# A change to a kernel

A Trainium2 kernel in Tile. Each change is traced through the code before it is run; then its result is given, and at the end why.

## The inputs

From the reference program:

~~~python
D_MODEL = 1024
BATCH = 1
SEQ = 512
DEPTH = 1
CHUNK = 64
Q_BLOCK = 128
D_A = D_MODEL // 2
N_A = 64
H_A = D_A // N_A
LORA_W = max(32, int(round(1.8 * D_A ** 0.5 / 32)) * 32)
LORA_A = max(32, int(round(1.8 * D_A ** 0.5 / 32)) * 32)
LORA_G = max(32, int(round(0.6 * D_A ** 0.8 / 32)) * 32)
LNX_EPS = 64e-5
D_B = D_MODEL // 2
HD_B = 64
H_B = D_B // HD_B
D_FF = ((8 * D_MODEL // 3 + 255) // 256) * 256
RMS_EPS = 1e-6
SHIFT_COLS = 3 * D_A + LORA_W + LORA_A + LORA_G
FOX_COLS = 3 * D_B + H_B
IN_COLS = SHIFT_COLS + FOX_COLS + 2 * D_MODEL
kernel_name = "rwkv7_fox_gated_macaron_block"
_drawn_inputs = setup_inputs
def setup_inputs(seed: int = 0) -> dict:
    key = jax.random.key(seed)
    ks = jax.random.split(key, 28)
    L = DEPTH
    f32 = jnp.float32
    def nrm(k, shape, scale):
        return jax.random.normal(k, shape, f32) * scale
    def gain(k, shape):
        return 1.0 + 0.05 * jax.random.normal(k, shape, f32)
    return {
        "x": nrm(ks[0], (BATCH, SEQ, D_MODEL), 1.0),
        "ffn1_norm": gain(ks[1], (L, D_MODEL)),
        "ffn1_w1": nrm(ks[2], (L, D_MODEL, D_FF), D_MODEL ** -0.5),
        "ffn1_w3": nrm(ks[3], (L, D_MODEL, D_FF), D_MODEL ** -0.5),
        "ffn1_w2": nrm(ks[4], (L, D_FF, D_MODEL), D_FF ** -0.5),
        "mix_norm": gain(ks[5], (L, D_MODEL)),
        "w_in": nrm(ks[6], (L, D_MODEL, IN_COLS), D_MODEL ** -0.5),
        "shift_mu": jax.random.uniform(ks[7], (L, SHIFT_COLS), f32),
        "rwkv_w0": jax.random.uniform(ks[8], (L, D_A), f32, -6.5, -1.5),
        "rwkv_w_up": nrm(ks[9], (L, LORA_W, D_A), 0.5 * LORA_W ** -0.5),
        "rwkv_a0": nrm(ks[10], (L, D_A), 0.1),
        "rwkv_a_up": nrm(ks[11], (L, LORA_A, D_A), LORA_A ** -0.5),
        "rwkv_g_up": nrm(ks[12], (L, LORA_G, D_A), LORA_G ** -0.5),
        "rwkv_k_k": 0.85 + 0.05 * jax.random.normal(ks[13], (L, D_A), f32),
        "rwkv_k_a": gain(ks[14], (L, D_A)),
        "rwkv_r_k": nrm(ks[15], (L, H_A, N_A), 0.1),
        "rwkv_lnx_g": gain(ks[16], (L, D_A)),
        "rwkv_lnx_b": nrm(ks[17], (L, D_A), 0.02),
        "rwkv_proj": nrm(ks[18], (L, D_A, D_MODEL), D_A ** -0.5),
        "fox_f_bias": 2.0 + 0.5 * jax.random.normal(ks[19], (L, H_B), f32),
        "fox_q_norm": gain(ks[20], (L, HD_B)),
        "fox_k_norm": gain(ks[21], (L, HD_B)),
        "fox_proj": nrm(ks[22], (L, D_B, D_MODEL), D_B ** -0.5),
        "w_out": nrm(ks[23], (L, D_MODEL, D_MODEL), D_MODEL ** -0.5),
        "ffn2_norm": gain(ks[24], (L, D_MODEL)),
        "ffn2_w1": nrm(ks[25], (L, D_MODEL, D_FF), D_MODEL ** -0.5),
        "ffn2_w3": nrm(ks[26], (L, D_MODEL, D_FF), D_MODEL ** -0.5),
        "ffn2_w2": nrm(ks[27], (L, D_FF, D_MODEL), D_FF ** -0.5),
        "final_norm": gain(jax.random.fold_in(key, 99), (D_MODEL,)),
    }
def setup_inputs(seed=0):
    import zlib
    import numpy as np
    out = dict(_drawn_inputs(seed))
    spreads = {}
    factors = {'rwkv_w_up': 8.0,
     'rwkv_a0': 5.371,
     'rwkv_k_k': 4.188,
     'rwkv_k_a': 3.855,
     'rwkv_lnx_g': 4.191,
     'rwkv_lnx_b': 8.0,
     'fox_q_norm': 7.86,
     'fox_k_norm': 8.0,
     'ffn2_norm': 3.047}
    for name, (base, spread) in spreads.items():
        noise = np.random.default_rng([zlib.crc32(name.encode()), seed]).standard_normal(out[name].shape)
        drawn = base * np.exp(spread * noise) if base else spread * noise
        out[name] = __import__('jax').numpy.asarray(drawn.astype(out[name].dtype))
    for name, factor in factors.items():
        out[name] = (out[name] * factor).astype(out[name].dtype)
    return out
~~~

## The kernel

This version passes the check below. Parts that the changes do not touch are left out, as marked.

~~~python
import math
from contextlib import ExitStack
import concourse.bass as bass
import concourse.tile as tile
from concourse import mybir
from concourse.masks import make_identity
from concourse._compat import with_exitstack
F32 = mybir.dt.float32
F32R = mybir.dt.float32r
BF16 = mybir.dt.bfloat16
AF = mybir.ActivationFunctionType
ALU = mybir.AluOpType
# ... lines 13 to 15 left out
P = 128
T = 512
D = 1024
KD = D // P
# ... lines 20 to 22 left out
NP = DA // P
# ... lines 24 to 49 left out
):
    nc = tc.nc
    class Queued:
        def __init__(q, eng, on=True):
            q.eng, q.last, q.on = eng, None, on
        def __getattr__(q, name):
            do = getattr(q.eng, name)
            def call(*a, **kw):
                with tc.issue_after(q.last.ins) if q.last else ExitStack():
                    q.last = do(*a, **kw)
                return q.last
# ... lines 61 to 63 left out
    def written(on):
        for e in (dve, act, pe):
            e.on, e.last = on, None
    cp = ctx.enter_context(tc.tile_pool(name="cp", bufs=1))
    xp = ctx.enter_context(tc.tile_pool(name="xp", bufs=1))
    wp = ctx.enter_context(tc.tile_pool(name="wp", bufs=2))
    tp = ctx.enter_context(tc.tile_pool(name="tp", bufs=4))
# ... lines 71 to 77 left out
    def tmp(name, shape=(P, T), dt=F32, tag="t", **kw):
        return tp.tile(list(shape), dt, tag=tag, name=name, **kw)
# ... lines 80 to 103 left out
        raw = wp.tile([P, kt, n], F32, tag="raw", name="raw", bufs=3)
# ... lines 105 to 108 left out
    def split_w(raw, kt, n, eng=None, hi_eng=None):
        hi = wp.tile([P, kt, n], F32R, tag="whi", name="whi", bufs=2)
        lo = wp.tile([P, kt, n], F32R, tag="wlo", name="wlo", bufs=2)
        (hi_eng or act).copy(hi[:], raw[:])
# ... lines 113 to 116 left out
    def mm3(ps, whi, wlo, xhi, xlo, first, last, onto=False):
        pe.matmul(ps, whi, xhi, start=first, stop=False, skip_group_check=onto)
        pe.matmul(ps, whi, xlo, start=False, stop=False, skip_group_check=onto)
        return pe.matmul(ps, wlo, xhi, start=False, stop=last, skip_group_check=onto)
# ... lines 121 to 124 left out
    def exact(ps, mat, src):
        hi, lo = tmp("shi", dt=F32R), tmp("slo", dt=F32R)
        act.copy(hi[:], src)
# ... lines 128 to 130 left out
    def split(dst_hi, dst_lo, src, hi_eng="act"):
        cast = act.copy(dst_hi, src) if hi_eng == "act" else dve.tensor_copy(dst_hi, src)
# ... lines 133 to 148 left out
    class Norm:
# ... lines 150 to 153 left out
        def scale(s, c, eng=None, src=None):
            g = pc(s.gain + c)
            src = xT[c][:] if src is None else src
            hi, lo = pair("h", c, s.place), pair("l", c, s.place)
            if eng is act:
                high = act.activation(hi[:], src, AF.Copy, scale=g)
            else:
                high = dve.tensor_scalar(hi[:], src, g, None, op0=ALU.mult)
            low = dve.scalar_tensor_tensor(lo[:], src, g, hi[:].bitcast(F32),
                                           op0=ALU.mult, op1=ALU.subtract)
            s.hi[c], s.lo[c] = hi, lo
            return high, low
        def square(s, c, eng=None, src=None):
            src = xT[c][:] if src is None else src
            if s.n == 0:
                s.acc = xp.tile([P, T], F32, tag="acc", name="acc", bufs=2)
                act.activation(s.acc[:], src, AF.Square)
            else:
                sq = tmp("sq")
                act.activation(sq[:], src, AF.Square)
                if s.n < KD - 1:
                    s.tail = (eng or pool).tensor_tensor(s.acc[:], s.acc[:], sq[:], op=ALU.add)
                else:
                    s.last = sq
            s.n += 1
        def add(s, c):
            s.scale(c)
            s.square(c)
        def parts(s, a=act, v=dve):
            if s.last is not None:
                v.tensor_tensor(s.acc[:], s.acc[:], s.last[:], op=ALU.add)
            s.sum = tmp("shi", dt=F32R), tmp("slo", dt=F32R)
            a.copy(s.sum[0][:], s.acc[:])
            v.tensor_tensor(s.sum[1][:], s.acc[:], f32(s.sum[0][:]), op=ALU.subtract)
        def cols(s, ps, whi, wlo, m, holes=(), ks=range(KD), begin=True, end=True):
            mms = []
            for k in ks:
                with tc.issue_after(holes.pop(0).ins) if holes else ExitStack():
# ... lines 192 to 197 left out
    g1 = tmp("g1", (8, P))
# ... lines 199 to 207 left out
    with tc.tile_pool(name="x0", bufs=1) as x0:
# ... lines 209 to 212 left out
        fhi, flo = [[x0.tile([P, KD, P], F32R, name=f"fw{n}{i}") for i in range(2)] for n in ("hi", "lo")]
# ... lines 214 to 229 left out
        def x_hi(c):
            nrm.hi[c] = pair("h", c)
            from_ = xps[c][:]
            if c % 2:
                qact.activation(nrm.hi[c][:], from_, AF.Copy, scale=pc(PAR_FFN1 + c))
# ... lines 235 to 241 left out
        def x_copy(c):
            qact.copy(xT[c][:], xps[c][:])
        def w_hi(i, h):
            k = slice(*HEAD[h])
            qact.copy(fhi[i][:, k], fraw[i][:, k])
# ... lines 247 to 253 left out
        def square(c):
            if c == 0:
                nrm.acc = xp.tile([P, T], F32, tag="acc", name="acc", bufs=2)
                qact.activation(nrm.acc[:], xT[c][:], AF.Square)
            else:
                nrm.last = tmp("sq")
                qact.activation(nrm.last[:], xT[c][:], AF.Square)
        def add():
            qdve.tensor_tensor(nrm.acc[:], nrm.acc[:], nrm.last[:], op=ALU.add)
# ... lines 263 to 292 left out
        for c in range(2, KD):
# ... lines 294 to 303 left out
            elif c < 6:
                square(c - 2 if c == 2 else c - 3)
# ... lines 306 to 314 left out
        for c in range(3, KD):
            square(c)
            add()
        nrm.last = None
        raw = load_raw([(0, ffn1_w3[0][:, P:2 * P])], KD, P)
        hi, lo = [wp.tile([P, KD, P], F32R, tag=tag, name=tag, bufs=2) for tag in ("whi", "wlo")]
        qact.copy(hi[:], raw[:])
# ... lines 322 to 367 left out
    KH, TH, LO, HI = KF // 2, T // 2, slice(0, D // 2), slice(D // 2, D)
    BLOCKS, EARLY = (KF - 2) // 4, 2
    class Seven:
# ... lines 371 to 387 left out
        def four(s, g):
            with tc.issue_after(s.summed.ins):
                dve.tensor_tensor(s.lo[g][:, :, TH:], s.hi[g][:, :, 0:TH], s.e[g], op=ALU.add)
        def three(s, g):
            with tc.issue_after(s.summed.ins):
# ... lines 393 to 402 left out
        def load(s, n, g):
            r, c, more = PARTS[n]
            src = s.rows(r, g)[:, :, (LO, HI)[c]]
            if more:
                nc.gpsimd.dma_start(s.sum[g], src, accum_op=ALU.add)
            else:
                with tc.issue_after(loads[-1].ins):
                    nc.sync.dma_start(s.sum[g], src)
        def weight(s, n, g):
            split(*s.slots[g], s.sum[g])
            if n < 6:
                s.load(n + 1, g)
        def out(s, ps, b, cols, by):
            o = s.O[b][:, cols]
            s.summed = dve.scalar_tensor_tensor(o, ps, by, o, op0=ALU.mult, op1=ALU.add)
# ... lines 418 to 420 left out
        def run(s):
            tc.keep_in_program_order(act.preload_act_table_set("natural_log_exp_and_others"))
            X, Y, Z, V = s.banks
            def mm(ps, n, i, k, fresh, cols=slice(0, T)):
# ... lines 425 to 427 left out
                part = cols.stop - cols.start < T
                if part:
# ... lines 430 to 432 left out
                return mm3(ps[i][:, cols], qh, ql, wh, wl, fresh and (not part or k == 8), stop, n in (2, 4, 5) or part and ps is V or n == 6 and k > 7)
# ... lines 434 to 464 left out
            for at, k in enumerate(first_k):
# ... lines 466 to 469 left out
                s.between(at)
# ... lines 471 to 485 left out
        def between(s, at):
# ... lines 487 to 491 left out
    class Wide:
        def __init__(s, hp, kind, nrm, w1, w3, w2, quads, residual, C=None):
# ... lines 494 to 515 left out
            a1, a0 = s.chain(s.end - 1), s.chain(s.end)
            sv.sum = [*a1, *s.B, a0[0], a0[1][:, 0:1]]
# ... lines 518 to 523 left out
        def plain(s, to, src):
            with tc.issue_after(loads[-1].ins):
# ... lines 526 to 566 left out
        def spots(s):
# ... lines 568 to 570 left out
            p1, p0 = [[tmp(f"p{b}{i}")[:] for i in range(2)] for b in (1, 0)]
# ... lines 572 to 578 left out
            s.last = tuple(t.rearrange("p k t -> p (k t)").rearrange("p (k t) -> p k t", k=2) for t in s.q[4])
# ... lines 580 to 583 left out
        def part(s, n):
            (a11, a12), (a21, a22) = [[x_[:, :, t:t + TH] for x_ in s.x] for t in (0, TH)]
            (s1, s4), (s2, s5) = [[g[1][:, :, t:t + TH] for g in (s.seven.lo, s.seven.hi)] for t in (0, TH)]
            return (a11, s1, s2, a22, s4, s5, a12)[n]
        def sums(s, n):
            (a11, a12), (a21, a22) = [[x_[:, :, t:t + TH] for x_ in s.x] for t in (0, TH)]
            to = s.part(n)
            if n == 1:
                dve.tensor_tensor(to, a21, a22, op=ALU.subtract)
            elif n == 2:
                dve.tensor_tensor(to, s.part(1), a11, op=ALU.subtract)
            elif n == 4:
                dve.tensor_tensor(to, a12, s.part(2), op=ALU.add)
            elif n == 5:
                dve.scalar_tensor_tensor(to, s.part(2), -1.0, a22, op0=ALU.mult, op1=ALU.subtract)
        def cast(s, n):
            act.copy(s.q[n][0], s.part(n))
        def low(s, n):
            hi, lo = s.q[n]
            dve.tensor_tensor(lo, s.part(n), f32(hi), op=ALU.subtract)
        def turn(s, fs, half):
# ... lines 605 to 609 left out
            for f in fs:
                cols = slice(half * TH, (half + 1) * TH)
                act.copy(s.seven.hidden(2 + 4 * s.end + f)[:, cols], s.turns[f][:, cols])
        def turn_all(s, b, fs):
# ... lines 614 to 617 left out
            for f in fs:
                act.copy(s.seven.hidden(2 + 4 * b + f), s.Y[b % 2][f % 2][:])
        def finish(s, m):
# ... lines 621 to 624 left out
            def each(f, *a):
                for i in range(2):
                    f(*[t[i][:] for t in a])
# ... lines 628 to 633 left out
            def scaled(to, func):
                for i in range(2):
                    act.activation(to[i], X[i][:], func, scale=s.rc[:, i:i + 1])
# ... lines 637 to 640 left out
            elif n == 0:
                each(act.copy, p, X)
            elif n == 2:
                each(act.copy, u2, X)
                if apart:
                    each(less, u2, Y)
            elif n == 6:
                each(plus, p, V)
            elif n == 5:
                each(act.copy, u3, X)
                each(less, u3, Y)
            elif n == 3:
                each(lambda to, x_: act.activation(to, x_, AF.Silu), s.sa, X)
                each(times, u3, s.sa)
            elif n == 4:
                if apart:
                    each(plus, u2, V)
                    if b == 0:
                        s.back(1)
                else:
                    each(less, u2, Y)
                each(times, u2, p)
        def back(s, b):
            for i in range(2):
                act.copy(s.X[b][i][:], s.aside[b][i])
# ... lines 666 to 688 left out
        def root(s):
            nrm = s.nrm
            for i in range(2):
                pe.matmul(s.ssum[:], onesr[:], nrm.sum[i][:], start=i == 0, stop=i == 1)
            nrm.rstd = xp.tile([P, T], F32, tag="rstd", name="rstd")
            act.activation(nrm.rstd[:], s.ssum[:], AF.Ln, bias=epsr[:, 0:1], scale=1.0 / D)
            act.activation(nrm.rstd[:], nrm.rstd[:], AF.Exp, scale=-0.5)
            s.sa = [xp.tile([P, T], F32, tag="acc", name=f"sa{i}", bufs=2)[:] for i in range(2)]
# ... lines 697 to 702 left out
        def blocks(s, pa, pb, more):
# ... lines 704 to 719 left out
            for at, steps in more.items():
                todo[at] = tuple(todo.get(at, ())) + steps
            for m, (b, n) in enumerate(s.order):
# ... lines 723 to 726 left out
                last = m + 2 >= len(s.order)
                if last:
                    sv.slots += s.ring[2 * m % 4:2 * m % 4 + 2]
                for h in range(2):
# ... lines 731 to 759 left out
                    if not last:
# ... lines 761 to 763 left out
                    elif h == 0:
                        sv.slots.insert(2, s.last)
# ... lines 766 to 772 left out
            sv.slots.append(tuple(tmp("g5", (P, 1, T), F32R)[:] for _ in range(2)))
            sv.junk = [tmp(f"osq{i}")[:] for i in range(2)]
# ... lines 775 to 778 left out
    class Middle(Seven):
        PARTED = LO, None
        def turn(s, c, bs, ps, behind):
            with tc.issue_after(behind.ins):
                for b in bs:
                    s.turned = pe.transpose(ps[:, b * P:(b + 1) * P], s.O[b][:, c * P:(c + 1) * P], ident[:])
        def done(s, n):
            for cols, to, b0 in ((HI, sums[1], 0),) if n == 4 else ((HI, sums[1], 2), (LO, sums[0], 2)) if n == 5 else ():
                for i in range(2):
                    s.power(b0 + i, cols, to)
        def between(s, at):
            X, Y, Z, V = s.banks
            s.low = Y + X
            if at >= 3:
                c = at + 1
                s.turn(c, range(NB), Z[c % 2], s.mm)
                turned = xQ[0][:, c - 4]
                act.copy(turned, Z[c % 2][:])
                nc.gpsimd.dma_start(xsave[c], turned)
                mix.scale(c, src=turned)
# ... lines 799 to 806 left out
    def tail(s, behind):
        for c in range(4):
            s.turn(c, (1,), s.low[c], behind)
        for c in range(4):
            s.parts = mix.scale(c, act, s.low[c][:])
        with tc.issue_after(s.parts[0].ins):
            s.power(1, LO, sums[0])
    def root(rc):
        dve.tensor_tensor(rc, sums[0][:], sums[1][:], op=ALU.add)
        act.activation(rc, rc, AF.Ln, bias=epsr[:, 0:1], scale=1.0 / D)
        act.activation(rc, rc, AF.Exp, scale=-0.5)
        dg = tmp("dg")
        for b in range(NB):
            dve.tensor_scalar(dg[:, b * P:(b + 1) * P], ident[:], rc[:, b:b + 1], None, op0=ALU.mult)
        return dg
    def spread_root(dg, behind):
        ps = bank("rows", pr)
        with tc.issue_after(behind.ins):
# ... lines 825 to 827 left out
    def keep(s):
        turned = [xQ[1][:, c] for c in range(4)]
        for c in range(4):
            act.copy(turned[c], s.low[c][:])
# ... lines 832 to 836 left out
    with tc.tile_pool(name="hp", bufs=1) as hp:
# ... lines 838 to 845 left out
        pe.last, dve.last, act.last = qpe.last, qdve.last, qact.last
# ... lines 847 to 850 left out
        wide.root()
# ... lines 852 to 866 left out
    with ExitStack() as mx:
        rp = mx.enter_context(tc.tile_pool(name="rp", bufs=1))
        holes = []
        sctx = ExitStack()
        sp = sctx.enter_context(tc.tile_pool(name="sp", bufs=1))
# ... lines 872 to 886 left out
        def shifted(o, src, rows, mu):
            act.activation(o[0:rows, :], src[0:rows, :], AF.Copy, scale=omu[0:rows, mu - PAR_MU:mu - PAR_MU + 1])
# ... lines 889 to 900 left out
        with tc.issue_after(seven1.parts[0].ins), tc.issue_after(seven1.parts[1].ins):
            diag = root(rc[:])
# ... lines 903 to 918 left out
        la = rp.tile([P, T], F32, name="la", tag="la")
        lg = tmp("lg")
        lgsave = dp.tile([96, T], F32, name="lgsave")
        fz = la
        def normed(ps, rows=P):
            u = tmp("u")
# ... lines 925 to 936 left out
        act.copy(lw[q0], la[q0, :])
        act.copy(lw[q2], la[q0, :])
        dve.tensor_tensor(lw[q1], la[q0, :], f32(lw[q0]), op=ALU.subtract)
        act.copy(lx[q1], la[q1, :])
        act.copy(lx[q0], la[q1, :])
# ... lines 942 to 950 left out
        for p in range(NP):
            za.append((zslots[2 * p], zslots[2 * p + 1]))
            for i, (w_, x_, par0, o) in enumerate(((uw, lw, PAR_W0, zslots[2 * p]), (ux, lx, PAR_A0, zslots[2 * p + 1]))):
                ps = bank("pz", (pr, pf)[i])
                with tc.issue_after(spread[2 * p + i].ins):
# ... lines 956 to 962 left out
        t2 = pctx.enter_context(tc.tile_pool(name="t2", bufs=1, side="right"))
        cmask = t2.tile([P, T], F32, name="cmask")
# ... lines 965 to 974 left out
        def prep(name, p, n=T):
            if p % 2 == 0:
                return alt[name]
            t = t2.tile([P, n], F32, name=name, tag=name)
            return t[:]
        def work(name, dt=F32):
            late = name in ("kka", "rk", "bon")
            return t2.tile([P, T], dt, name=name, tag="sb" if late else "sa", bufs=3 if late else 5)
        def column(c0, p, o, mu):
            ps = bank("pk")
            mms = mix.cols(ps[:], *load_w(win(c0 + p * P), KD, P), P)
            u = t2.tile([P, T], F32, name="u", tag="u", bufs=3)
# ... lines 987 to 990 left out
        class Columns:
            def __init__(s, name, at):
                s.ps = bank(name)
                s.w = load_w(win(at), KD, P)
            def go(s, ks=range(KD), behind=()):
                s.mms = mix.cols(s.ps[:], *s.w, P, [behind] if behind else [], ks, ks[0] == 0, ks[-1] == KD - 1)
                return s.mms[-1]
        class Gate(Columns):
# ... lines 999 to 1001 left out
            def out(s):
                g = xp.tile([P, T], F32, tag="acc", name="gs", bufs=2)
                if s.m < NP:
                    dve.tensor_tensor(g[:], s.ps[:], mix.rstd[:], op=ALU.mult)
                else:
                    act.copy(g[:], s.ps[:])
                nc.gpsimd.dma_start(gsave[s.m], g[:])
        def plain_gate(m):
            gate = Gate(m)
            gate.go()
            gate.out()
            return gate.mms
        after = []
        def step(p):
            if p % 3 == 0:
                k, r = spare[2], spare[3]
            else:
                k, r = [t2.tile([P, T], F32, name=f"{n}{p}")[:] for n in "kr"]
# ... lines 1020 to 1025 left out
            act.activation(kk[:], k[:], AF.Copy, scale=pc(PAR_KK + p))
# ... lines 1027 to 1031 left out
            act.activation(t[:], a[:], AF.Identity, bias=nka[:, p:p + 1], scale=pc(PAR_KA + p))
            dve.scalar_tensor_tensor(k[:], t[:], 1.0, k[:], op0=ALU.add, op1=ALU.mult)
            with tc.issue_after(after[-1].ins) if after else ExitStack():
# ... lines 1035 to 1038 left out
            with tc.issue_after(logs.ins):
                act.activation(Pi[:], cz[:], AF.Exp, scale=DEC)
                act.activation(Pp[:, :, 1:C + 1], ch(cz), AF.Exp, scale=-DEC)
# ... lines 1042 to 1045 left out
            with tc.issue_after(mms[2].ins):
# ... lines 1047 to 1050 left out
            with tc.issue_after(logs.ins):
                act.activation(rn[:], rn[:], AF.Ln, bias=tiny[:, 0:1])
            act.activation(rn[:], rn[:], AF.Exp, scale=-0.5)
# ... lines 1054 to 1061 left out
            for q in range(2):
                s = slice(q * 64, (q + 1) * 64)
                dve.tensor_tensor(G[p][q][s, :, 1, :], ch(r)[s], Pp[s, :, 1:C + 1], op=ALU.mult)
            column(2 * DA, p, v, 8)
            mms = plain_gate(p)
            gps = [pr.tile([P, 8, 2, C], F32, tag="b", name="gp") for _ in range(2)]
            for a_ in range(2):
                with tc.issue_after(mms[5].ins):
                    for c in range(8):
                        for q in range(2):
                            g = (a_ + q) % 2
                            s = slice(q * 64, (q + 1) * 64)
                            o = slice((1 - q) * 64, (2 - q) * 64)
                            cc = g * 8 + c
                            gm = pe.matmul(gps[g][o, c], BK[s, cc], G[p][q][s, cc], start=True, stop=True)
                for q in range(2):
                    g = (a_ + q) % 2
                    o = slice((1 - q) * 64, (2 - q) * 64)
                    dve.tensor_tensor(
                        G[p][q][o, g * 8:(g + 1) * 8].rearrange("p c a t -> p c (a t)"),
                        gps[g][o].rearrange("p c a t -> p c (a t)"),
                        gmask[o].rearrange("p a t -> p (a t)").unsqueeze(1).broadcast_to([64, 8, 2 * C]),
                        op=ALU.mult)
            for q in range(2):
                r0 = (1 - q) * 64
                un = (q * NP + p) * NC
                nc.gpsimd.dma_start(Ld[un:un + NC].rearrange("c s t -> s c t"), G[p][q][r0:r0 + C, :, 0, :])
                pool.memset(G[p][q][r0:r0 + C, :, 0, :], 0.0)
            rk = work("rk")
            dve.scalar_tensor_tensor(rk[:], r[:], pc(PAR_RK + p), k[:], op0=ALU.mult, op1=ALU.mult)
            ps = bank("pn", pr)
            hi, lo = work("rhi", F32R), work("rlo", F32R)
            split(hi[:], lo[:], rk[:])
            with tc.issue_after(gm.ins):
                pe.matmul(ps[:], bonesr[:], hi[:], start=True, stop=False)
                pe.matmul(ps[:], bonesr[:], lo[:], start=False, stop=True)
            bon = work("bon")
            dve.tensor_tensor(bon[:], ps[:], v[:], op=ALU.mult)
            act.activation(bon[:], bon[:], AF.Identity, bias=pc(PAR_LB + p))
            nc.sync.dma_start(bsave[p], bon[:])
        for p in range(NP):
            step(p)
        pctx.close()
        t2 = fctx.enter_context(tc.tile_pool(name="fx", bufs=1, side="right"))
        Lu = Ls[:].rearrange("p a b -> p (a b)").rearrange("p (s t) -> p s t", t=C)
        nc.gpsimd.dma_start(Lu, Ld[:])
        pool.memset(Tall[:], 0.0)
        TT = t2.tile([P, 2 * T], F32, tag="pt", name="TT")
        pool.memset(TT[:], 0.0)
        pool.memset(TT[:, 0:C * C:C + 1], 1.0)
        TT = TT[:].rearrange("p (a b) -> p a b", b=C)
        prod = t2.tile([P, C * C // 4], F32, name="prod", tag="tr", bufs=2)
        for t in range(C - 1):
            n, m = t + 1, C - 1 - t
            pv = prod[:, 0:n * m].rearrange("p (a b) -> p a b", b=m)
            dve.tensor_tensor(pv, TT[:, 0:n, t:t + 1].broadcast_to([P, n, m]),
                              Lu[:, t, n:C].unsqueeze(1).broadcast_to([P, n, m]), op=ALU.mult)
            inv = dve.tensor_tensor(TT[:, 0:n, n:C], TT[:, 0:n, n:C], pv, op=ALU.add)
        tw = nc.scalar.dma_start(Td[:], TT)
        Tb = Tall[:].rearrange("p (a c t) -> p a c t", a=2, c=NC)
        tv = Td[:].rearrange("(q i u) s t -> q i s u t", q=2, i=2)
        for i in range(2):
            for q in range(2):
                o = i * 64 + q * C
                nc.gpsimd.dma_start(
                    Tb[o:o + C].rearrange("p a c t -> p (a c) t")[:, :, q * C:(q + 1) * C], tv[q, i])
        def heads():
            return [(p, q) for p in range(NP) for q in range(2)]
        def half(q):
            return slice(q * 64, (q + 1) * 64)
        def gate(c0, m, g):
            ps = bank("pgt")
            mix.cols(ps[:], *load_w(win(c0 + m * P), KD, P), P, holes)
            dve.tensor_tensor(g, ps[:], mix.rstd[:], op=ALU.mult)
            with tc.issue_after(qks["last"].ins):
                qks["tanh"] = act.activation(g, g, AF.Tanh, scale=0.5)
        def early(n):
            m = n + NP + 3
            g = xp.tile([P, T], F32, tag="acc", name="gs", bufs=2)
            gate(COL_GA, m, g[:])
            nc.sync.dma_start(gsave[m], g[:])
        class Rows(Columns):
            def __init__(s, p, n):
                c0, s.par0 = ((COL_Q, PAR_Q), (COL_KF, PAR_K))[n]
                s.o = t2.tile([P, T], F32, name=f"qk{c0}{p}", tag=f"qk{c0}{p}")
                s.at = c0 + p * P
            def weights(s):
                super().__init__("pq", s.at)
            def load(s, holes=()):
                s.weights()
                mix.cols(s.ps[:], *s.w, P, holes)
            def out(s):
                dve.tensor_tensor(s.o[:], s.ps[:], mix.rstd[:], op=ALU.mult)
            def high(s):
                s.hi = tmp("shi", dt=F32R)
                act.copy(s.hi[:], s.sq[:])
            def square(s):
                s.sq = tmp("qsq")
                act.activation(s.sq[:], s.o[:], AF.Square)
            def sum(s, behind=None):
                lo = tmp("slo", dt=F32R)
                dve.tensor_tensor(lo[:], s.sq[:], f32(s.hi[:]), op=ALU.subtract)
                s.ps = bank("pq2", pf)
                with tc.issue_after(behind.ins) if behind else ExitStack():
                    for i, part in enumerate((s.hi, lo)):
                        last = pe.matmul(s.ps[:], bonesr[:], part[:], start=i == 0, stop=i == 1)
                return last
            def log(s):
                s.rn = tmp("qrn")
                act.activation(s.rn[:], s.ps[:], AF.Ln, bias=epsr[:, 0:1], scale=1.0 / 64)
            def root(s):
                qks["last"] = act.activation(s.rn[:], s.rn[:], AF.Exp, scale=-0.5)
            def scale(s):
                dve.scalar_tensor_tensor(s.o[:], s.o[:], pc(s.par0), s.rn[:], op0=ALU.mult, op1=ALU.mult)
        def each(rows, *names):
            for name in names:
                for r in rows:
                    getattr(r, name)()
        def load_qk(p, holes=()):
            rows = [Rows(p, n) for n in range(2)]
            for r in rows:
                r.load(holes)
                r.out()
            for r in rows:
                each([r], "square", "high", "sum")
            for r in rows:
                each([r], "log", "root", "scale")
            qks[p] = [r.o for r in rows]
        qks = {}
        vw = [load_w([(0, W[k0 * P:(k0 + 2) * P, COL_VF:COL_VF + 512])], 2, 512, dve) for k0 in range(0, KD, 2)]
        vt = []
        vps = [bank(f"pv{b}", q_) for b, q_ in zip(range(NB), (pm, pm, pf, pf))]
        for kg, (wh, wl) in enumerate(vw):
            for b in range(NB):
                bs = slice(b * P, (b + 1) * P)
                for k in range(2):
                    kk = kg * 2 + k
                    mm3(vps[b][:], mix.hi[kk][:, bs], mix.lo[kk][:, bs], wh[:, k, :], wl[:, k, :],
                        kk == 0, kk == KD - 1)
        for b in range(NB):
            o = vtp.tile([P, T], F32, name=f"vt{b}", tag=f"vt{b}")
            act.activation(o[:], vps[b][:], AF.Copy, scale=rc[:, b:b + 1])
            vt.append(o)
        plain_gate(NP)
        plain_gate(NP + 1)
        FR = slice(64, 72)
        nf = t2.tile([P, T], F32, name="nf", tag="tr", bufs=2)
        act.activation(nf[FR, :], fz[FR, :], AF.Abs)
        act.activation(nf[FR, :], nf[FR, :], AF.Exp, scale=-1.0)
        act.activation(nf[FR, :], nf[FR, :], AF.Ln, bias=onec[FR, 0:1])
        klc = [t2.tile([P, T], F32R, name=f"klc{q}", tag=f"klc{q}") for q in range(2)]
        for q in range(2):
            pool.memset(f32(klc[q][:]), 0.0)
        rows = [Rows(p, n) for p in range(2) for n in range(2)]
        a0, b0, a1, b1 = rows
        for r in (a0, b0):
            r.load()
            act.copy(r.o[:], r.ps[:])
        a1.load()
        b1.weights()
        at = b1.go(range(2))
        act.on, dve.on, act.last, dve.last = True, True, None, inv
        for r in (a0, b0):
            dve.tensor_tensor(r.o[:], r.o[:], mix.rstd[:], op=ALU.mult)
        dve.scalar_tensor_tensor(nf[FR, :], fz[FR, :], 0.0, nf[FR, :], op0=ALU.min, op1=ALU.subtract)
        a0.square()
        a0.high()
        b0.square()
        dve.tensor_tensor_scan(fz[FR, :], ones[FR, 0:1].broadcast_to([8, T]), nf[FR, :], initial=0.0, op0=ALU.mult, op1=ALU.subtract)
        at = b1.go(range(2, 6), a0.sum(at))
        a1.out()
        b0.high()
        ahead = Gate(NP + 2)
        b1.go(range(6, KD), b0.sum(at))
# ... lines 1236 to 1259 stand in the diff
            b1.scale()
        for p in range(2):
            qks[p] = [r.o for r in rows[2 * p:2 * p + 2]]
        RD = [sp.tile([P, 2, NP, 2, 64], F32, name=f"RD{i}", tag=f"RD{i}") for i in range(4)]
        Rs, Ds = [RD[i // 2][:, i % 2] for i in range(4)], [RD[2 + i // 2][:, i % 2] for i in range(4)]
        for q in range(2):
            pool.memset(Rs[0][half(q), :, q, :], 0.0)
            for i in range(4):
                o = (1 - q) * 64
                pool.memset(Rs[i][o:o + 32, :, q, :], 0.0)
                pool.tensor_copy(Ds[i][half(q), :, q, :],
                                 ident[half(q), half(q)].unsqueeze(1).broadcast_to([64, NP, 64]))
        def stage(c, behind=None):
            late = ExitStack()
            if behind:
                late.enter_context(tc.issue_after(behind.ins))
            vp = pr.tile([P, NP, 2, 64], F32, tag="b", name="vp")
            for p in range(NP):
                pe.transpose(vp[0:64, p].rearrange("p a b -> p (a b)"), vs[p][:, c * C:(c + 2) * C], ident[:])
            bp = pr.tile([P, NP, 2, 64], F32, tag="b", name="bp")
            for p in range(NP):
                pe.transpose(bp[:, p].rearrange("p a b -> p (a b)"),
                             BKs[p][:, c:c + 2].rearrange("p c a b -> p (c a b)"), ident[:])
            late.close()
            for j in range(2):
                Rj, Dj = Rs[(c + j) % 4], Ds[(c + j) % 4]
                for q in range(2):
                    o = 32 + (1 - q) * 64
                    act.copy(Rj[o:o + 32, :, q, :], vp[j * C:(j + 1) * C, :, q, :])
                    act.copy(Dj[half(1 - q), :, q, :], bp[half(j), :, q, :])
        stage(0)
        read = []
        for c in range(NC):
            R, Rn, Dt = Rs[c % 4], Rs[(c + 1) % 4], Ds[c % 4]
            cs = slice(c * C, (c + 1) * C)
            xps = pr.tile([P, 2, 64], F32, tag="b", name="xps")
            for p, q in heads()[::-1]:
                o = (p // 2) * 64 + q * C
                with tc.issue_after(ahead.ins):
                    hx = pe.matmul(xps[o:o + C, p % 2, :], G[p][q][:, c, 0, :], R[:, p, q, :], start=True, stop=True,
                                   tile_position=(0, o))
            Xs = sp.tile([P, 2, 64], F32, tag="Xs", name="Xs", bufs=2)
            read.append(dve.tensor_copy(Xs[:], xps[:]))
            ups = pr.tile([P, 2, 64], F32, tag="b", name="ups")
            for p in range(NP):
                h = half(p // 2)
                hu = pe.matmul(ups[h, p % 2, :], Tb[h, p % 2, c, :], Xs[h, p % 2, :], start=True, stop=True)
            for i in range(2):
                act.copy(R[64:96, 2 * i:2 * i + 2, 0, :], ups[64 * i:64 * i + 32])
                act.copy(R[0:32, 2 * i:2 * i + 2, 1, :], ups[64 * i + 32:64 * i + 64])
            if c + 1 < NC:
                sps = pr.tile([P, NP, 64], F32, tag="b", name="sps")
                for p, q in heads()[::-1]:
                    hs = pe.matmul(sps[half(q), p, :], Dt[:, p, q, :], R[:, p, q, :], start=True, stop=True)
            yps = pr.tile([P, NP, C], F32, tag="b", name="yps")
            for p, q in heads()[::-1]:
                with tc.issue_after(hs.ins):
                    hy = pe.matmul(yps[half(q), p, :], R[:, p, q, :], G[p][q][:, c, 1, :], start=True, stop=True)
            if c + 1 < NC:
                for q in range(2):
                    dve.tensor_tensor(Rn[half(q), :, q, :], sps[half(q)],
                                      PC[half(q), :, c:c + 1].broadcast_to([64, NP, 64]), op=ALU.mult)
            holes += [hx, hx, hu, hu, hy, hy] + [hy] * (c >= NC // 2)
            if c % 2 == 0 and c + 2 < NC:
                stage(c + 2, hy)
            act.copy(V4[:, :, cs], yps[:])
        AHEAD = (1, 6, 9, 12)
        yb = []
        pts = t2.tile([P, 2, T], F32, tag="pt", name="pts")
        qb = [rp.tile([P, T], F32R, name="qb0", tag="la"), t2.tile([P, T], F32R, name="qb1", tag="qb1")]
        for p in range(NP):
            qp, kp = qks[p]
            qa = [t2.tile([P, T], F32R, tag=f"qa{q}", name=f"qa{q}") for q in range(2)]
            kb = [t2.tile([P, T], F32R, tag=f"kb{q}", name=f"kb{q}") for q in range(2)]
# ... lines 1334 to 1341 stand in the diff
                dve.tensor_copy(kb[q][h_, :], kp[h_, :])
                dve.tensor_copy(kb[q][g_, :], kp[h_, :])
                dve.tensor_copy(qb[q][g_, :], sel[g_, h:h + 1].broadcast_to([64, T]))
                if not q:
                    behind.enter_context(tc.issue_after(read[AHEAD[p]].ins))
                dve.tensor_tensor(klc[q][h_, :], kp[h_, :], f32(kb[q][h_, :]), op=ALU.subtract)
                dve.tensor_tensor(qa[q][g_, :], qp[h_, :], f32(qa[q][h_, :]), op=ALU.subtract)
                behind.close()
            mx_ = [tp.tile([P, 2 * NB], F32, tag=f"mx{q}", name=f"mx{q}", bufs=2) for q in range(2)]
            for i, bl in enumerate(((0, 1), (2,), (3,))):
                at = {b: sum(c + 1 for c in bl[:j]) * P for j, b in enumerate(bl)}
                w = sum(b + 1 for b in bl) * P
                lps, trs = [], []
                for q in range(2):
                    lp = pf.tile([P, T], F32, tag="b", name="lp")
                    lps.append(lp)
                    for b in bl:
                        n, bs = (b + 1) * P, slice(b * P, (b + 1) * P)
                        l = lp[:, at[b]:at[b] + n]
                        pe.matmul(l, qa[q][:, bs], kb[q][:, 0:n], start=True, stop=False)
                        pe.matmul(l, qb[q][:, bs], klc[q][:, 0:n], start=False, stop=False)
                        pe.matmul(l[:, b * P:n], identb[:], dmask[:], start=False, stop=True)
                for q in range(2):
                    pt, mx = pts[:, q], mx_[q]
                    for b in bl:
                        n, mb = (b + 1) * P, mx[:, b:b + 1]
                        l = lps[q][:, at[b]:at[b] + n]
                        dve.tensor_reduce(mb, l, axis=AX.X, op=ALU.max, negate=True)
                        act.activation(pt[:, at[b]:at[b] + n], l, AF.Exp, bias=mb, accum_out=mx[:, NB + b:NB + b + 1])
                    sb_ = mx[:, NB + bl[0]:NB + bl[-1] + 1]
                    dve.reciprocal(sb_, sb_)
                    for b in bl:
                        v = pt[:, at[b]:at[b] + (b + 1) * P]
                        dve.tensor_scalar(v, v, mx[:, NB + b:NB + b + 1], None, op0=ALU.mult)
                for q in range(2):
                    tpp = lps[q]
                    for k in range(w // P):
                        pe.transpose(tpp[:, k * P:(k + 1) * P], pts[:, q, k * P:(k + 1) * P], ident[:])
                    tr = t2.tile([P, T], F32, tag="tr", name="tr", bufs=2)
                    act.copy(tr[:, 0:w], tpp[:, 0:w])
                    trs.append(tr)
                av = lps[1]
                for j, b in enumerate(bl):
                    for k in range(b + 1):
                        o = at[b] + k * P
                        for q in range(2):
                            h = 2 * p + q
                            pe.matmul(av[half(q), j * P:(j + 1) * P], vt[k][:, h * 64:(h + 1) * 64],
                                      trs[q][:, o:o + P], start=k == 0, stop=k == b)
                dve.tensor_copy(qp[:, bl[0] * P:(bl[-1] + 1) * P], av[:, 0:len(bl) * P])
                if p == 0 and i < 2:
                    load_qk(i + 2, holes)
                elif 3 * p + i < 3 * NP - 1:
                    early(3 * p - 2 + i)
            yb.append(qp)
        def proj(m, wt, y):
            wh, wl = load_w([(0, wt[0][:, m * P:(m + 1) * P])], NP, P)
            ps = bank("ppj")
            for k in range(NP):
                mm3(ps[:], wh[:, k, :], wl[:, k, :], y[k][0], y[k][1], k == 0, k == NP - 1)
            return ps
        def halves(tiles):
            return [t[:, i * 8:(i + 1) * 8].rearrange("p c a t -> p (c a t)") for t in tiles for i in range(2)]
        with tc.issue_after(qks["tanh"].ins):
            logs = act.preload_act_table_set("natural_log_exp_and_others")
        gslot = halves([g for gg in G for g in gg])
        tslot = [Tall[:, i * T:(i + 1) * T] for i in range(4)]
        ya = [duo(f"BK{p}", f"ya{p}", F32R) for p in range(NP)]
        ya = [[t[:, i] for i in range(2)] for t in ya]
        gup = gslot[10]
        nc.sync.dma_start(gup[0:96, :], rwkv_g_up[0])
        lg = gslot[11]
        nc.sync.dma_start(lg[0:96, :], lgsave[:])
        bons = gslot[12:16]
        for p in range(NP):
            nc.sync.dma_start(bons[p], bsave[p])
        for p in range(NP):
            y = vs[p]
            yc = bank("yc", pr)
            pe.matmul(yc[:], center[:], y, start=True, stop=True)
# ... lines 1422 to 1426 left out
            with tc.issue_after(logs.ins):
                act.activation(rn, ps[:], AF.Ln, bias=epsl[:, 0:1], scale=1.0 / 64)
                act.activation(rn, rn, AF.Exp, scale=-0.5)
# ... lines 1430 to 1436 left out
        for p in range(NP):
            o = vtp.tile([P, T], F32R, name=f"yh{p}", tag=f"vt{p}")
            l = t2.tile([P, T], F32R, name=f"yl{p}", tag=f"qk{COL_KF}{p}")
# ... lines 1440 to 1447 left out
        slot = [h[:, i] for h in [duo(f"RD{p}", f"ga{p}") for p in range(NP)] for i in range(2)]
        for m in range(KD):
            nc.gpsimd.dma_start(slot[m], gsave[m])
            if NP <= m < NP + 3:
                with tc.issue_after(read[-1].ins):
                    dve.tensor_tensor(slot[m], slot[m], mix.rstd[:], op=ALU.mult)
        def late_tanh(m, behind):
            if m < NP + 3:
                with tc.issue_after(behind.ins):
                    act.activation(slot[m], slot[m], AF.Tanh, scale=0.5)
# ... lines 1458 to 1475 left out
        for m in range(KD):
            wh, wl = load_w([(0, w_out[0][:, m * P:(m + 1) * P])], KD, P)
            ps = bank("pw")
            with tc.issue_after(done.ins) if m else ExitStack():
# ... lines 1480 to 1484 left out
    class Last(Seven):
        PARTED = (slice(0, TH), slice(TH, T))
        def part(s, b, cols):
            s.power(b, cols, s.wide.small[0])
            nr = s.wide.small[2]
            dve.tensor_scalar(nr[:, b:b + 1], s.wide.small[0][:, b:b + 1], 1.0 / D, RMS_EPS, op0=ALU.mult, op1=ALU.add)
            o = s.O[b][:, cols]
            dve.tensor_tensor(o, o, s.fg[:, cols], op=ALU.mult)
        def whole(s, b, cols, other):
# ... lines 1494 to 1496 left out
            act.activation(r, rest[:, b:b + 1], AF.Ln, bias=nr[:, b:b + 1], scale=1.0 / D)
            act.activation(r, r, AF.Exp, scale=-0.5)
            dve.scalar_tensor_tensor(o, o, r, s.fg[:, cols], op0=ALU.mult, op1=ALU.mult)
            act.activation(o2, o2, AF.Copy, scale=r)
# ... lines 1501 to 1503 left out
        def done(s, n):
            if n == 1:
                nc.sync.dma_start(s.fg, final_norm.unsqueeze(0).broadcast_to([P, D]))
            for i in range(2):
                if n == 4:
                    s.part(i, HI)
                if n == 5:
                    s.part(2 + i, LO)
                    s.whole(2 + i, HI, LO)
        def finished(s, i, cols):
# ... lines 1514 to 1523 left out
            act.activation(r[:, b], rest[:, b], AF.Ln, bias=nr[:, b], scale=1.0 / D)
            act.activation(r[:, b], r[:, b], AF.Exp, scale=-0.5)
            for j, queue in enumerate((nc.sync, nc.scalar)):
                low, high = [slice(h + j * TH, h + (j + 1) * TH) for h in (0, T)]
                o, o2 = s.O[i][:, low], s.O[i][:, high]
                dve.scalar_tensor_tensor(o, o, r[:, b], s.fg[:, low], op0=ALU.mult, op1=ALU.mult)
                act.activation(o2, o2, AF.Copy, scale=r[:, b])
                nc.sync.dma_start(out[0, P:2 * P, low], o)
                queue.dma_start(out[0, P:2 * P, high], o2)
    osave = dp.tile([NB, P, D], F32, name="osave")
    with tc.tile_pool(name="hp", bufs=1) as hp:
        hp.tile([P, 96], F32, name="lead")
        wide = Wide(hp, Last, nrm2, ffn2_w1[0], ffn2_w3[0], ffn2_w2[0], xS, osave)
        def tokens(m):
# ... lines 1538 to 1540 left out
            o = wide.seven.hi[1][:, m] if m < 4 else tmp("on")[:]
            act.copy(o, ps[:])
# ... lines 1543 to 1555 left out
        wide.root()
# ... lines 1557 to 1596 left out
~~~

## The check

Each version is built for the chip and then run in the instruction-level simulator with its race detector on. The run must end, and the outputs must be finite and agree with the reference within bounds. A version can fail by a data race, a semaphore race, a deadlock, NaN or inf, wrong values, a read of memory that it has not written, or a refusal by the build. The simulator fills memory that was never written with NaN and refuses most reads of bytes that still belong to an earlier tile. Tile gives a tile its slot at its first write; tiles of one tag take their slots in the order in which the code first writes them, while other ready work may be reordered; a deadlock over slots is found when the kernel is built. The race detector takes semaphore waits and drains, with what follows from them, as order. Queue order serves between TensorE's matmuls and transposes, except in the row-tile case below; on another engine it does not order a compute instruction's write after an earlier compute instruction's read, whatever the distance. It also counts as data races, when nothing orders them, two engines on one PSUM bank and 32-partition quadrant, reads included; two matmuls from different row tiles of one tiling mode into one bank and quadrant; and two Pool instructions in which different Q7 cores both read or both write the same 16 partitions, the cores being counted from each operand's start partition. A wait on an engine's compute instruction covers its earlier compute instructions. Most reads of SBUF or PSUM bytes last written under another tensor's name are refused, padding included.

## Change 1, to the kernel above

~~~diff
--- before.py
+++ after.py
@@ -1236,24 +1236,26 @@
         a1.square()
         a0.log()
         a1.high()
-        each((a0,), "root")
-        each((b0,), "log", "root")
+        a0.root()
         for q in range(2):
             o = (1 - q) * 64
             dve.tensor_copy(klc[q][o:o + 8, :], fz[FR, :])
-        a0.scale()
+        b1.out()
+        b1.square()
+        b0.log()
         at = ahead.go(range(2))
         at = ahead.go(range(2, 6), a1.sum(at))
+        a0.scale()
+        b1.high()
+        b0.root()
+        gate_out, ahead = ahead.out, ahead.go(range(6, KD), b1.sum(at))
         b0.scale()
-        b1.out()
         for q in range(2):
             o = (1 - q) * 64
             dve.tensor_tensor(klc[q][o + 32:o + 40, :], fz[FR, :], f32(klc[0][FR, :]), op=ALU.subtract)
-        b1.square()
-        b1.high()
-        gate_out, ahead = ahead.out, ahead.go(range(6, KD), b1.sum(at))
         each((a1,), "log", "root", "scale")
         each((b1,), "log", "root")
+        rooted = act.last
         gate_out()
         act.on = dve.on = False
         with tc.issue_after(dve.last.ins):
@@ -1334,8 +1336,9 @@
             for q in range(2):
                 h_, g_ = half(q), half(1 - q)
                 h = 2 * p + q
-                act.copy(qa[q][h_, :], qp[h_, :])
-                act.copy(qb[q][h_, :], qp[h_, :])
+                with tc.issue_after(rooted.ins):
+                    act.copy(qa[q][h_, :], qp[h_, :])
+                    act.copy(qb[q][h_, :], qp[h_, :])
                 behind = ExitStack()
                 if q:
                     behind.enter_context(tc.issue_after(read[AHEAD[p]].ins))
~~~

### Trace

1. The hunks.
- 1a: `b0.log`/`b0.root` leave their place before the `klc` copies; `b1.out`, `b1.square`, `b0.log` now follow those copies. `a0.scale` moves behind `a1.sum`. `b1.high`, `b0.root` and the last `ahead.go` with `b1.sum` move ahead of `b0.scale` and the `klc` subtracts. Touched: tag "t" tiles (`qsq`, `shi`, `slo`, `qrn`, pool `tp`, bufs=4), the "pq" banks, the "pq2" banks from `pf`, the ACT and DVE chains.
- 1b: `rooted = act.last`, a new name only.
- 1c: the `qa`/`qb` ACT copies get a NoSync edge to `rooted`.

2. Which tiles share slots? `tmp` uses `tag="t"` in `tp` with bufs=4. Each Rows object takes four: `sq` (ACT), `hi` (ACT), `lo` (DVE, in `sum`), `rn` (ACT, in `log`). Releases: `sq` after the `lo` subtract, `hi` and `lo` after the two `bonesr` matmuls, `rn` after `scale`. `act.on, dve.on` are True here, so both engines keep written order.

3. Old order of first writes: a0.sq, a0.hi, b0.sq, a0.lo, b0.hi, b0.lo, a1.sq, a0.rn, a1.hi, b0.rn, a1.lo, b1.sq, b1.hi, b1.lo, a1.rn, b1.rn. At b0.rn the live set is a1.sq, a0.rn, a1.hi, b0.rn: four. `a0.scale()` stood on DVE before `a1.sum`, so a0.rn was freed and a1.lo got its slot. After that b0.rn, b1.sq, b1.hi, b1.lo never exceed four.

4. New order: the same up to a1.hi, then b1.sq, b0.rn, a1.lo, b1.hi, b1.lo, a1.rn, b1.rn. Slots by hand:
- a0.sq, a0.hi, b0.sq, a0.lo take four; the first three a0 tiles go after a0's sum.
- b0.hi, b0.lo come and go with b0.sq after b0's sum.
- a1.sq: live 1. a0.rn: live 2. a1.hi: live 3.
- b1.sq from `b1.square()`: live 4.
- b0.rn from `b0.log()`: a fifth tile is wanted.

5. Can any of the four be released before b0.rn is written?
- a1.sq is last read by `dve.tensor_tensor(lo[:], s.sq[:], f32(s.hi[:]), op=ALU.subtract)` in `a1.sum`. That instruction first writes a1.lo, a tag "t" tile that comes after b0.rn in written order and itself needs a free slot.
- a1.hi is read by that subtract and by the matmuls after it.
- a0.rn is read by `a0.scale()`, which now stands on the DVE chain after the `a1.sum` subtract.
- b1.sq is read by `b1.high()`, behind `b0.log()` on the ACT chain, and by `b1.sum`.

Every release depends on a1.lo or on b0.rn being written, and neither has a slot.

6. Does another order of granting escape? b1.sq is written before both b0.rn and a1.lo, since tiles of one tag are first written in code order. With a1.sq, a0.rn, a1.hi, b1.sq held, zero slots remain, so even letting a1.lo pass b0.rn gives it nothing. Could `a0.scale` run early? `Queued.call` wraps each instruction in `tc.issue_after(q.last.ins)`, which pins it behind the a1.lo subtract. Lines 61 to 63 of `Queued` are left out; the printed `call` and the `on` switch show the chain. The cycle: a1.lo waits for a slot, the slot waits for `a0.scale`, `a0.scale` waits for a1.lo. A slot deadlock is found at build time.

7. Remaining places. `b1.out()` reads `b1.ps`, closed by `b1.go(range(6, KD), ...)` written earlier, and runs before `b1.sum` rebinds `s.ps`; the right bank is read. `b0.log()` reads the "pq2" bank of `b0.sum`, written before it. The `pf` tiles: a0.pq2 is freed by `a0.log`, b0.pq2 by `b0.log`, which is written before `a1.sum`; the buffer count of `pf` and the body of `bank` are left out.

8. Value order. `b0.root` follows `b0.log` and precedes `b0.scale`; `a0.root` precedes `a0.scale`; `b1.high` follows `b1.square` and precedes `b1.sum`. The `klc` subtract still follows the copies that write `klc[0][FR, :]` (q=0, o=64, rows 64:72). No operand, dtype or shape changes.

9. `rooted` is `b1.root`'s Exp on ACT. The copies in 1c read `qp`, written by `scale` calls; for p=0 that is `a0.scale`, for p=1 `a1.scale`, itself near `b1.root` in order. `b1.root` depends on nothing written later than 1c, so this edge points backward in program order and adds no cycle of its own.

10. Weighing. Values, banks and operands hold. The slot cycle on tag "t" in steps 4 to 6 holds on every schedule: five tiles wanted, four slots, and each release behind the blocked writes. The forecast is a deadlock reported while the kernel is built, before any simulation.

Verdict before the run: it deadlocks (chance of passing: 4 in 100).

### Result

The version deadlocked.

~~~text
DeadlockException: Deadlock detected!
Tile qb0_4975 (needed by I-4985, InstTensorCopy from kernel.py::1347) is waiting for a slot of tag 'la' of pool 'rp' (bufs=1); all of that tag's slots are held by la_2679.
Tile ga0_6269 (needed by I-6273, InstDMACopy from kernel.py::1453) is waiting for a slot of tag 'RD0' of pool 'sp' (bufs=1); all of that tag's slots are held by RD0_4163.
Tile ga2_6271 (needed by I-6277, InstDMACopy from kernel.py::1453) is waiting for a slot of tag 'RD2' of pool 'sp' (bufs=1); all of that tag's slots are held by RD2_4165.
Tile ga1_6270 (needed by I-6275, InstDMACopy from kernel.py::1453) is waiting for a slot of tag 'RD1' of pool 'sp' (bufs=1); all of that tag's slots are held by RD1_4164.
Tile whi_5079 (needed by I-5081, InstTensorCopy from kernel.py::112) is waiting for a slot of tag 'whi' (without tag= or offset=, a tile's tag is its name) of pool 'wp' (bufs=2); all of that tag's slots are held by whi_4082, whi_5047.
Tile qrn_4109 (needed by I-4110, InstActivation from kernel.py::59) is waiting for a slot of tag 't' of pool 'tp' (bufs=4); all of that tag's slots are held by qrn_4099, qsq_4097, qsq_4107, shi_4101.
Tile raw_5298 (needed by I-5299, InstDMACopy from kernel.py::106) is waiting for a slot of tag 'raw' (without tag= or offset=, a tile's tag is its name) of pool 'wp' (bufs=3); all of that tag's slots are held by raw_5077, raw_5170, raw_5202.
If the tiles on a line above must be live at the same time, raise bufs= for their tag or give some of them another tag.
  line 1596, in kernel: with tile.TileContext(nc, schedule_with_timeline_sim=True) as tc:
~~~

## Trying a fix

Steps 4 to 6 found it: `qrn_4109` is b0.rn, and its four tag 't' holders are a0.rn (`qrn_4099`), a1.sq (`qsq_4097`), b1.sq (`qsq_4107`) and a1.hi (`shi_4101`). One freed slot would still strand a1.lo. Moving both `qrn` tiles to tag "tr" spares the new order.

~~~diff
--- before.py
+++ after.py
@@ -1168,5 +1168,5 @@
                 return last
             def log(s):
-                s.rn = tmp("qrn")
+                s.rn = t2.tile([P, T], F32, name="qrn", tag="tr", bufs=2)
                 act.activation(s.rn[:], s.ps[:], AF.Ln, bias=epsr[:, 0:1], scale=1.0 / 64)
             def root(s):
~~~

Tag "t" then peaks at a1.sq, a1.hi, b1.sq and a1.lo: exactly four. Tag "tr" already has two slots of this width; `prod` and `nf` are finished before `a0.log`, and each later pair of `tr` tiles ends before `load_qk` writes its `qrn`. At most a0.rn and b0.rn overlap, so two slots suffice without added space. The left-out lines 1256 to 1259 and a fault hidden behind the deadlock remain the risk. Chance of passing: 88 in 100.

The patched version passed the check.

The pass confirms that the build no longer deadlocks and the outputs stay right; the patched version was not run on a chip. It cures the fault and keeps the new order. "both `qrn` tiles" is too few: `log` serves all rows, `load_qk` included. "each later pair" holds only for pairs written before a `load_qk`. There `qrn` and `tr` now share two slots, so a `qrn` waits until a `tr` tile is released. Lines 1256 to 1259 are not left out: the diff of change 1 prints them. The slot counts of the try rest on the chain in `Queued`, whose lines 61 to 63 are left out.

## Why change 1 failed

By the check, first writes of one tag follow code order, and Tile frees a slot only after every access to its tile. Where the tiles live at one point of the written order outnumber `bufs`, the next first write is served only if some holder's last reader can run ahead of it. Here none can, since each waits for a slot for b0.rn or a1.lo. Before the change, `a0.scale()` stood ahead of `a1.sum`, and `b1.square()` behind it, which kept tag "t" within its four slots.

On a chip. The build stops while the instructions are being ordered, so no program exists and nothing reaches a chip.

The trace in hindsight. Steps 4 to 6 decided it, and the message's holders bear out their count. Step 1 is wrong on one point: `b0.root` already stood ahead of `b0.scale` and the `klc` subtracts, and the change moves it later; steps 4 to 6 do not rest on this. Step 10's "five tiles wanted" stops at b0.rn; a1.lo would be a sixth, so one more slot would not have been enough. Step 6 rested on `Queued`, part of which is left out; the deadlock agrees with the chain holding. Step 7 left `pf` and `bank` open; the message lists no `pf` tile as waiting. Step 9's `rooted` edge stands in the patched version, which builds, so it makes no cycle.

To carry over. When calls are reordered on engines chained by `issue_after`, count the live tiles of each shared tag in written order against `bufs`. At a full count, check that some holder's last reader needs no new slot of that tag and does not come, by chain or by data, after an instruction that does.
